# A change to a kernel

A Trainium2 kernel in raw Bass. Each change is traced through the code before it is run; then its result is given, and at the end why.

## The inputs

From the reference program:

~~~python
D_MODEL = 1024
BATCH = 1
SEQ = 128
DEPTH = 2
DEC_BATCH = 1
DEC_SEQ = 128
PAST_LEN = 128
GRID_W = 64
MA_HEADS = 4
MA_DK = 128
MA_DV = 128
MA_CHUNK = 64
NA_HEADS = 8
NA_DH = 64
NA_KR_MAX = 8
NA_KC = 16
NA_QB = 16
NA_KB = NA_QB + NA_KC
CTX_QBLOCK = 128
HG_HEADS = 4
HG_DK = 128
HG_DV = 128
HG_CHUNK = 32
BRANCH_W = 512
MA_W = MA_HEADS * MA_DK
NA_W = NA_HEADS * NA_DH
HG_W = HG_HEADS * HG_DK
N_GROUPS = 4
EXP_PER_GROUP = 4
N_EXPERTS = N_GROUPS * EXP_PER_GROUP
TOP_K_INNER = 2
D_EXPERT = 512
ROPE_BASE = 10000.0
LN_EPS = 1e-5
RMS_EPS = 1e-6
DEEPNORM_ALPHA = (2 * DEPTH) ** 0.25
DEEPNORM_BETA = (8 * DEPTH) ** -0.25
IN_SIZES = (MA_W, MA_W, MA_HEADS * MA_DV, MA_HEADS * MA_DV,
            MA_HEADS, MA_HEADS, MA_HEADS, MA_HEADS,
            NA_W, NA_W, NA_W,
            HG_W, HG_W, HG_W, HG_HEADS * HG_DV, HG_HEADS * HG_DV,
            D_MODEL, D_MODEL, D_MODEL)
N_IN = sum(IN_SIZES)
kernel_name = "hybrid_mlstm_natten_hgrn2_hmoe_diffusion_step"
~~~

The reference program's inputs, by name, type and shape:

~~~text
x_prompt: float32 [1, 128, 1024]
x_sample: float32 [1, 128, 1024]
c: float32 [1, 1024]
cache_na_k: float32 [1, 2, 8, 128, 64]
cache_na_v: float32 [1, 2, 8, 128, 64]
state_mlstm_C: float32 [1, 2, 2, 4, 128, 128]
state_mlstm_n: float32 [1, 2, 2, 4, 128]
state_mlstm_m: float32 [1, 2, 2, 4]
state_hgrn: float32 [1, 2, 2, 4, 128, 128]
c_ctx: float32 [1024]
w_mod: float32 [2, 1024, 6144]
b_mod: float32 [2, 6144]
w_in: float32 [2, 1024, 9232]
b_in: float32 [2, 9232]
mlstm_fbias: float32 [2, 2, 4]
hgrn_lb_logits: float32 [2, 2, 512]
na_rpb: float32 [2, 8, 15, 31]
w_branch: float32 [2, 3, 512, 1024]
w_out: float32 [2, 1024, 1024]
ln_g: float32 [2, 2, 1024]
ln_b: float32 [2, 2, 1024]
w_rg: float32 [2, 1024, 4]
w_re: float32 [2, 1024, 16]
w_e1: float32 [2, 16, 1024, 512]
w_e3: float32 [2, 16, 1024, 512]
w_e2: float32 [2, 16, 512, 1024]
~~~

## The kernel

This version passes the check below. Parts that the changes do not touch are left out, as marked.

~~~python
from contextlib import ExitStack
import numpy as np
import concourse.bass as bass
from concourse import mybir
F32 = mybir.dt.float32
U8 = mybir.dt.uint8
I32 = mybir.dt.int32
ALU = mybir.AluOpType
ACT = mybir.ActivationFunctionType
X = mybir.AxisListType.X
P = 128
D = 1024
DEPTH = 2
G = 2
KT = D // P
W = 512
HEADS = 4
# ... lines 18 to 30 left out
SLOT = KT * W
N_MOD, N_IN, N_BR, N_OUT = 12, 18, 3, 2
MOD_SLOT = list(range(N_MOD))
IN_SLOT = [N_MOD + c for c in range(N_IN)]
FIRST_EXPERT_SLOT = N_MOD + N_IN + N_BR + N_OUT
SLOTS = FIRST_EXPERT_SLOT + 3 * NE
CAP = P // 2
PASSES = G * P // CAP
STEPS = PASSES * NE
assert N_IN % RING == 0
CF_F, CF_B, CQ, CI, AQ, AK, AV, AO, BQ, BK, BV, CG = range(12)
CHUNK_COL = [3600, 4112, 4624, 5136, 0, 512, 1024, 1536, 2064, 2576, 3088, 5648] + [6160 + W * j for j in range(6)]
GATES_COL = 2048
GATE_BUF = [CF_F, CF_B, CQ, CI, AQ, AK]
LEVELS = [64, 32, 16, 8, 4, 2, 1]
# ... lines 46 to 53 stand in the diff
def mod_row(vec, half_, g):
    return 2 * (2 * vec + half_) + g
def ring_order(l):
    order = []
    for c in range(N_IN):
        order.append(("in", l, c))
        if c in MODS_AFTER[l]:
            order.append(("mod",) + MODS_AFTER[l][c])
    order += [("branch", l, b) for b in range(N_BR)] + [("out", l, hf) for hf in range(N_OUT)]
    return [("none", l, i) for i in range(-len(order) % RING)] + order
RING_ORDER = [ring_order(l) for l in range(DEPTH)]
AT = [{item: i for i, item in enumerate(order)} for order in RING_ORDER]
FIRST_EXPERT = [len(order) for order in RING_ORDER]
BASE = [sum(n + PASSES * 3 * NE for n in FIRST_EXPERT[:l]) for l in range(DEPTH)]
AHEAD = 2
RING_BASE = [BASE[l] - AHEAD * l for l in range(DEPTH)]
EMPTY = [sum(item[0] == "none" for item in order) for order in RING_ORDER]
def stream_slot(kind, l, i):
    at = {"mod": MOD_SLOT, "in": IN_SLOT}.get(kind, list(range(N_MOD + N_IN + (N_BR if kind == "out" else 0), SLOTS)))
    return l * SLOTS + at[i]
# ... lines 74 to 79 left out
CONST, N_CONST = fields([("ident", P), ("fold", MROWS), ("tri_f", P), ("tri_b", P), ("rest_f", P), ("rest_b", P),
# ... lines 81 to 83 left out
CONST_EARLY, CONST_USED = CONST["tri_f"][0], CONST["level_f"][0]
LDATA, N_LDATA = fields([("C0", 2 * W), ("S0", 2 * W), ("rpb", 2 * W), ("ck", W), ("cv", W), ("w_gates", KT * MROWS),
                         ("w_route", KT * MROWS), ("b_gates", 16), ("fbias", 8), ("n0", 8), ("m0", 16),
# ... lines 87 to 124 left out
assert max(H_AT + T_AT) < TURN_AT and T_AT[0] <= LB_AT and LB_AT + 4 < H_AT[H_ROUNDS.index(("silu", 0, 0))]
assert all(ready_quarter(12 + j, 0) - 1 > (H_AT[-3] if j < 4 else T_AT[T_ROUNDS.index(("gate", 1, 0))]) for j in range(6))
def build(nc, dram, out):
    ctx = ExitStack()
    with ctx:
        def sb(name, shape, dt=F32):
            return ctx.enter_context(nc.sbuf_tensor(name, shape, dt))
        def sem(name):
            return ctx.enter_context(nc.semaphore(name))
        ring = sb("ring", [P, RING, SLOT])
        bias_ring = sb("bias_ring", [P, RING, W])
        fullest = sb("fullest", [P, 1], I32)
        const = sb("const", [P, CONST_USED])
        ldata = sb("ldata", [P, N_LDATA])
        x = sb("x", [P, G, D])
        hT = sb("hT", [P, KT, G * P])
        ch = sb("ch", [P, G, 12, W])
        values = sb("values", [P, G, HEADS, P + 1])
        spare = sb("spare", [P, 4, W])
        o_norm, lb = spare[:, 0:2, :], spare[:, 2:4, :]
        scT = sb("scT", [P, KT, G])
        scZ = sb("scZ", [P, KT, ZC + MROWS])
        rows = sb("rows", [P, DEPTH, W])
        row_mem = nc.dram_tensor("row_mem", (DEPTH, MROWS * W), F32, kind="Internal").ap()
        mod = sb("mod", [P, DEPTH, 4, MROWS])
# ... lines 150 to 184 left out
        xgT = tbuf[:, 0:2 * W].rearrange("p (k s) -> p k s", k=KT)
# ... lines 186 to 195 left out
        mod_scratch = mod[:, 0, 0, 0:KT * G].rearrange("p (k g) -> p k g", k=KT)
        ahead_slot = [chf[:, 8 * W:8 * W + SLOT], chf[:, 16 * W:16 * W + SLOT]]
        early_slot = [hbuf[:, 0:SLOT], tbuf[:, 0:SLOT], chf[:, 8 * W:8 * W + SLOT], chf[:, 16 * W:16 * W + SLOT]]
        small_at = [0]
        def small(*shape):
            n = int(np.prod(shape))
# ... lines 202 to 204 left out
            if len(shape) == 2:
                v = v.rearrange("p (a b) -> p a b", a=shape[0])
            if len(shape) == 3:
                v = v.rearrange("p (a b c) -> p a b c", a=shape[0], b=shape[1])
# ... lines 209 to 237 left out
        psum = ctx.enter_context(nc.psum_tensor("psum", [P, 8, W], F32))
# ... lines 239 to 244 left out
        def bank(b, n=1):
            return psum[:, b, :] if n == 1 else psum[:, b:b + n, :]
# ... lines 247 to 264 left out
        def c_(name):
            a, n = CONST[name]
            return const[:, a:a + n]
# ... lines 268 to 270 left out
        ident = c_("ident")
# ... lines 272 to 278 left out
        sig = l_("b_rows")
        fold = c_("fold")
        rpb = l_("rpb").rearrange("p (a n) -> p a n", a=2)
        w_gates = l_("w_gates").rearrange("p (k n) -> p k n", k=KT)
        w_route = l_("w_route").rearrange("p (k n) -> p k n", k=KT)
# ... lines 284 to 288 left out
        lb_loaded = sem("lb_loaded")
# ... lines 290 to 293 left out
        ahead_loaded = [sem(f"ahead_loaded{i}") for i in range(AHEAD)]
        slot_loaded = [sem(f"slot_loaded{i}") for i in range(RING)]
        bias_loaded = [sem(f"bias_loaded{i}") for i in range(RING)]
        slot_used = sem("slot_used")
        ln_loaded = sem("ln_loaded")
        silu_c = sem("silu_c")
        exp_c = sem("exp_c")
        lb_max = sem("lb_max")
        lb_exp = sem("lb_exp")
        lb_sum = sem("lb_sum")
        rows_added = sem("rows_added")
        cols_filled = sem("cols_filled")
        x_ready = sem("x_ready")
# ... lines 307 to 312 stand in the diff
        proj_filled = sem("proj_filled")
        proj_read = sem("proj_read")
        sig_exp = sem("sig_exp")
        gates_ready = sem("gates_ready")
        sig_plus = sem("sig_plus")
        h_pe, h_act, h_dve, h_pool = sem("h_pe"), sem("h_act"), sem("h_dve"), sem("h_pool")
        t_pe, t_act, t_dve, t_pool = sem("t_pe"), sem("t_act"), sem("t_dve"), sem("t_pool")
        h_widened = sem("h_widened")
        h_exp = sem("h_exp")
        h_plus = sem("h_plus")
        h_forget = sem("h_forget")
        h_square = sem("h_square")
        t_half = sem("t_half")
# ... lines 326 to 365 left out
        class Chain:
            def __init__(self, eng, s, per, index=0):
                self.eng, self.s, self.per, self.index, self.n = eng, s, per, index, 0
            def __call__(self, ins, alone=None):
                self.n += 1
                ins.then_inc(self.s, 1)
                self.eng.wait_ge(self.s, self.index * self.per + self.n)
                if alone is not None:
                    self.eng.sem_inc(alone, 1)
            def close(self):
                assert self.n <= self.per, (self.s, self.n)
                if self.n < self.per:
                    self.eng.sem_inc(self.s, self.per - self.n)
        def proj(l, c, g):
            return l * (2 * N_IN) + (2 * RING + 2 * c + g + 1)
# ... lines 381 to 387 stand in the diff
            return p * (3 * NE) + e * 3 + (BASE[l] + RING + FIRST_EXPERT[l] + j + 1)
        def ring_e(l, j):
            return (RING_BASE[l] + FIRST_EXPERT[l] - AHEAD + j) % RING
        def arrived_e(l, p, e, j):
            return p * (NE * 16) + e * 16 + ((RING_BASE[l] + FIRST_EXPERT[l] - AHEAD + j) // RING + 1) * 16
        def step(l, p, e):
            return l * STEPS + p * NE + (e + 1)
        def credit(eng, counts):
            for s, per in counts:
                eng.sem_inc(s, per)
        PE_STEP = ((gathered, 1), (sel_turned, 1), (hid_turned, 1), (spread, 4))
        ACT_STEP = ((up_exp, 1), (selT_ready, 1), (hidT_ready, 1), (eout_ready, 1))
# ... lines 400 to 417 left out
        half_before = [sum(N_HALF.get(r[0], 0) for r in T_ROUNDS[:n]) for n in range(NT)]
        halves = sum(N_HALF.get(r[0], 0) for r in T_ROUNDS)
# ... lines 420 to 431 left out
        def _(sp):
            def load(l, i):
# ... lines 434 to 438 left out
                else:
                    sp.dma_start(ring[:, j, :], dram["stream"][stream_slot(kind, item_l, n)]).then_inc(slot_loaded[j], 16)
            def load_early(i):
                m = (EARLY_MOD[0] + EARLY_MOD[1])[i]
                sp.dma_start(early_slot[i], dram["stream"][stream_slot("mod", 0, m)]).then_inc(early_loaded[i], 16)
            def norm_and_gates(l, sub):
                r = mod_row(GATE[sub], 0, 0)
                sp.dma_start(lnb[sub], dram["ln"][l * 2 + sub]).then_inc(ln_loaded, 16)
# ... lines 447 to 449 left out
            def layer_data(l):
                sp.dma_start(ldata[:, :BIG_LDATA], dram["ldata"][l, :, :BIG_LDATA]).then_inc(ldata_loaded, 16)
            def bounds_data():
                sp.dma_start(lb_e, dram["lb_logits"]).then_inc(lb_loaded, 16)
            sp.dma_start(scT[:, :, :], dram["c_cols"]).then_inc(c_loaded, 16)
            load_early(0)
            sp.dma_start(const[:, :CONST_EARLY], dram["const"][:, :CONST_EARLY]).then_inc(ident_loaded, 16)
            sp.wait_ge(rows_zero, 1)
            for l in range(DEPTH):
                sp.dma_start(rows[0:MROWS, l, :], dram["ldata"][l, 0:MROWS, BIG_LDATA:]).then_inc(b_rows_loaded, 16)
            load_early(1)
            sp.dma_start(x[:, :, :], dram["x"]).then_inc(x_loaded, 16)
            for l in range(DEPTH):
                for i, (kind, _, c) in enumerate(RING_ORDER[l]):
                    load(l, i)
                    if kind == "in":
                        sp.wait_ge(proj_read, l * (2 * N_IN) + (2 * c + 2))
                        sp.dma_start(bias_ring[:, c % RING, :], dram["b_in"][l * N_IN + c]).then_inc(bias_loaded[c % RING], 16)
                    if (kind, c, l) == ("in", 0, 0):
                        load_early(2)
                        load_early(3)
                    if (kind, c, l) == ("in", 1, 0):
                        sp.dma_start(const[:, CONST_EARLY:], dram["const"][:, CONST_EARLY:CONST_USED]).then_inc(const_loaded, 16)
                        layer_data(l)
                        sp.wait_ge(early_filled, 2)
                        bounds_data()
                    if (kind, c, l) == ("in", 0, 1):
                        sp.wait_ge(ldata_free, l + 1)
                        layer_data(l)
                        bounds_data()
                    if (kind, c) == ("branch", 0):
                        sp.wait_ge(h_dve, l * NH + NH)
                        sp.wait_ge(h_act, l * NH + NH)
                        sp.wait_ge(h_pool, l * NH + NH)
                        sp.wait_ge(state_stored, l * N_STATE + N_STATE)
                        norm_and_gates(l, 0)
                sp.wait_ge(kv_stored, l * 32 + 32)
# ... lines 487 to 492 stand in the diff
                    r = ring_e(l, j)
                    sp.wait_ge(slot_used, used_e(l, p, e, free))
                    sp.dma_start(ring[:, r, :], dram["stream"][e * 3 + (l * SLOTS + FIRST_EXPERT_SLOT + j)]).then_inc(slot_loaded[r], 16)
                def first_pass():
                    expert_slot(0, 0, 2, 2 - RING - AHEAD)
                    expert_slot(0, 1, 0, 0 - RING - AHEAD)
                    expert_slot(0, 1, 1, 1 - RING - AHEAD)
                    expert_slot(0, 1, 2, 2 - RING)
                    with sp.Fori(2, NE) as e:
                        for j in range(3):
                            expert_slot(0, e, j, j - RING)
                def expert_pass(p):
                    with sp.Fori(0, NE) as e:
                        for j in range(3):
                            expert_slot(p, e, j, j - RING)
                def no_pass():
                    for j in range(3):
# ... lines 510 to 515 stand in the diff
                sp.dma_start(out["y"][g], x[:, g, :]).then_inc(y_stored, 16)
            sp.wait_ge(y_stored, 16 * G)
            sp.wait_ge(kv_stored, 32 * DEPTH)
            sp.wait_ge(state_stored, N_STATE * DEPTH)
            sp.wait_ge(hgrn_stored, 16 * DEPTH)
        @block.tensor
        def _(pe):
            pe.sem_inc(slot_used, RING)
            credit(pe, PE_STEP)
            pe.wait_ge(silu_c, 1)
            def slot(l, *item):
                i = AT[l][item]
                j = (RING_BASE[l] + i) % RING
                pe.wait_ge(slot_loaded[j], arrived(l, i))
                return ring[:, j, :].rearrange("p (k n) -> p k n", k=KT)
            def turn(b, src):
                for j in range(4):
                    mm = pe.transpose(psum[:, b, j * P:(j + 1) * P], src[:, j * P:(j + 1) * P], ident)
# ... lines 534 to 541 left out
            def mod_products(w, m, b, start, stop):
                for k in range(KT):
                    j = k % 4
                    mm = pe.matmul(psum[MROWS * j:MROWS * (j + 1), b, :], scZ[:, k, ZC - 2 * m:ZC - 2 * m + MROWS], w[:, k, :],
                                   start=(start and k < 4), stop=(stop and k >= 4))
                return mm
            def early_mod(part):
                for i in range(2):
                    n = 2 * part + i
                    pe.wait_ge(early_loaded[n], 16)
                    mm = mod_products(early_slot[n].rearrange("p (k n) -> p k n", k=KT), EARLY_MOD[part][i], T, i == 0, i == 1)
                mm.then_inc(early_filled, 1)
                pe.wait_ge(ident_loaded, 16)
                pe.wait_ge(rows_added, part + 1)
                mod_columns([0], T + 1).then_inc(cols_filled, 1)
            def narrow(w, b):
                for k in range(KT):
# ... lines 559 to 565 left out
            def mod_columns(layers, b):
                for l in layers:
                    for j in range(4):
                        at = 4 * (l - layers[0]) + j
                        mm = pe.matmul(psum[:, b, at * MROWS:(at + 1) * MROWS], rows[:, l, j * P:(j + 1) * P], fold,
                                       start=True, stop=True)
                return mm
            for l in range(DEPTH):
# ... lines 574 to 608 left out
                def t_round(n):
# ... lines 610 to 635 left out
                    if kind in ("read_f", "read_b"):
                        d = 0 if kind == "read_f" else 1
                        if (d, g) == (0, 1):
                            for h, hp in enumerate(tiles):
                                pe.matmul(psum[:, T + 1, 304 + 2 * h:306 + 2 * h], qTa[:, hp], l_("n0")[:, h::HEADS], start=True, stop=True)
                        for h, hp in enumerate(tiles):
                            mm = pe.matmul(psum[:, T + h // 2, (h % 2) * (P + 1):(h % 2 + 1) * (P + 1)], em[:, d, hp], values[:, g, h, :],
                                           start=True, stop=True)
                    if kind == "inter":
                        for d in range(2):
                            for h, hp in enumerate(tiles):
                                mm = pe.matmul(psum[:, T + d, hp], qTa[:, hp], C0[:, d, h, :], start=True, stop=True)
                    if kind == "state":
                        for d in range(2):
                            for h, hp in enumerate(tiles):
                                mm = pe.matmul(psum[:, T + d, hp], dg[:, d, hp], values[:, 0, h, 0:P], start=True, stop=True)
# ... lines 652 to 670 left out
                    if kind == "na_out":
                        for j, jp in enumerate(tiles):
# ... lines 673 to 679 left out
                    else:
                        mm.then_inc(t_pe, 1)
                if EMPTY[l]:
                    pe.sem_inc(slot_used, EMPTY[l])
                if l == 0:
                    early_mod(0)
                    pe.wait_ge(x_loaded, 16)
                    for g in range(G):
                        turn_x(l, 0, g, 2 + 2 * g)
                def turn_branch(b):
                    for g in range(G):
                        for k in range(BT):
# ... lines 692 to 700 stand in the diff
                        if part == 0:
                            pe.wait_ge(xt_read, g + 1)
                        else:
                            if g == 0:
                                early_mod(1)
                            pe.wait_ge(*((xt_first, 1) if g else (xt_read_act, 2)))
                    elif part == 0:
                        turn_x(l, 0, g, 2 + 2 * g)
# ... lines 709 to 714 stand in the diff
                        before_first_chunk(q)
                    if q == T_AT[0]:
                        pe.wait_ge(const_loaded, 16)
                        pe.wait_ge(ldata_loaded, l * 16 + 16)
                    in_order(h_round, t_round, q)
                    if q == TURN_AT:
                        pe.wait_ge(h_dve, l * NH + NH)
                        pe.wait_ge(t_dve, l * NT + NT)
                        turn_branch(0)
                        turn_branch(1)
                        pe.wait_ge(rows_added, all_added(l))
                        pe.matmul(psum[0:MROWS, EX, :], fold, rows[:, l, :], start=True, stop=True).then_inc(rows_summed, 1)
                        mod_columns(range(l, DEPTH), EX + 1).then_inc(cols_filled, 1)
                    w = slot(l, "in", l, c)
                    if part == 0 and c:
                        pe.wait_ge(proj_read, proj(l, c - 1, g))
                        if g == 0 and c - 1 in MODS_AFTER[l]:
                            pe.wait_ge(rows_added, added(*MODS_AFTER[l][c - 1]))
                    for k in range(4 * part, 4 * part + 4):
                        mm = pe.matmul(bank(PJ + g), hT[:, k, g * P:(g + 1) * P], w[:, k, :], start=(k == 0), stop=(k == KT - 1))
                    if part:
                        mm.then_inc(slot_used if g else proj_filled, 1)
                    if q % 4 == 3 and c in MODS_AFTER[l]:
                        lm, m = MODS_AFTER[l][c]
                        w = slot(l, "mod", lm, m)
                        pe.wait_ge(proj_read, proj(l, c, 0))
                        mod_products(w, m, PJ, True, True).then_inc(slot_used, 1)
# ... lines 742 to 764 left out
                def out_proj(g, hf):
                    w = slot(l, "out", l, hf)
                    for k in range(KT):
                        mm = pe.matmul(bank(2 * hf + g), hT[:, k, g * P:(g + 1) * P], w[:, k, :],
                                       start=(k == 0), stop=(k == KT - 1))
                    mm.then_inc(slot_used if g else out_filled, 1)
                def route(g):
                    for k in range(KT):
                        mm = pe.matmul(psum[:, 4, 20 * g:20 * g + 20], hT[:, k, g * P:(g + 1) * P], w_route[:, k, 0:20],
                                       start=(k == 0), stop=(k == KT - 1))
                    mm.then_inc(rt_filled, 1)
                def tokens_back(g):
                    for b in range(2):
                        for j in range(4):
                            mm = pe.transpose(psum[:, 2 * b + g, j * P:(j + 1) * P], hT[:, 4 * b + j, g * P:(g + 1) * P], ident)
                        mm.then_inc(h2_turned, 1)
                out_proj(0, 0)
                out_proj(0, 1)
                out_proj(1, 0)
                turn_x(l, 1, 0, 4)
                out_proj(1, 1)
# ... lines 786 to 798 stand in the diff
                pe.matmul(psum[:, T, NE:2 * NE], rest[1], sent[:, 1, :], start=False, stop=True)
                pe.matmul(psum[:, T, 2 * NE:3 * NE], ones, sent[:, 0, :], start=True, stop=False)
                pe.matmul(psum[:, T, 2 * NE:3 * NE], ones, sent[:, 1, :], start=False, stop=True).then_inc(ranked, 1)
                pe.wait_ge(h2_ready, l * 4 + 4)
                w_down = ring[:, ring_e(l, 2), :].rearrange("p (k n) -> p k n", k=BT)
                halves_of = [slice(0, CAP), slice(CAP, P)]
                def gather(n, part, at):
                    pe.wait_ge(pick_ready, n + 2)
                    pe.wait_ge(xg_ready, n + part if at == XG else n)
                    for j in range(4):
                        for g in range(G):
                            mm = pe.matmul(psum[:, at, j * P:(j + 1) * P], h2tok[:, g, (4 * part + j) * P:(4 * part + j + 1) * P],
                                           e_pick[:, g, :], start=(g == 0), stop=(g == G - 1))
                    mm.then_inc(gathered, 1)
                def up(j, p, e, i, ahead=False, rest=None):
                    if ahead:
                        pe.wait_ge(ahead_loaded[j], l * 16 + 16)
                        w_up = ahead_slot[j].rearrange("p (k n) -> p k n", k=KT)
                    else:
                        pe.wait_ge(slot_loaded[ring_e(l, j)], arrived_e(l, p, e + i, j))
                        w_up = ring[:, ring_e(l, j), :].rearrange("p (k n) -> p k n", k=KT)
                    for k in range(KT):
                        if rest is not None and k == KT // 2:
                            pe.wait_ge(xg_ready, rest)
                        for hf in range(2):
                            mm = pe.matmul(psum[halves_of[hf], UP[j], 0:FE // 2], xgT[:, k, halves_of[i]], w_up[:, k, hf * (FE // 2):(hf + 1) * (FE // 2)],
                                           start=(k == 0), stop=(k == KT - 1))
# ... lines 826 to 830 left out
                def pair(p, e, first=False, last=False):
                    for i in range(2):
# ... lines 833 to 838 left out
                        for g in range(G):
                            mm = pe.transpose(psum[:, OUT, g * P:(g + 1) * P], e_sel[:, g, :], ident)
# ... lines 841 to 845 left out
                        for j in range(2):
                            mm = pe.transpose(psum[:, UP[0], j * P:(j + 1) * P], ehid[:, j * P:(j + 1) * P], ident)
# ... lines 848 to 873 left out
                    gather(n, 1, OUT)
                    pe.wait_ge(xg_ready, n + 1)
                    up(0, p, 0, 0, ahead=isinstance(p, int), rest=n + 2)
                    pair(p, 0, first=True)
                    with pe.Fori(2, NE - 3, 2) as e:
                        pair(p, e)
                    n_fullest = fullest_expert(pe, l) if isinstance(p, int) else None
                    pair(p, NE - 2, last=True)
                    return n_fullest
                def no_pass():
                    pe.wait_ge(slot_used, used_e(l, 1, 0, -1))
                    pe.sem_inc(slot_used, (PASSES - 1) * 3 * NE)
# ... lines 886 to 892 stand in the diff
            act.preload_act_table_set("natural_log_exp_and_others")
            act.wait_ge(c_loaded, 16)
            act.activation(mod_scratch, scT[:, :, :], ACT.Exp, scale=-1.0).then_inc(exp_c, 1)
            def modulate(l, sub, g, at, both=1):
                act.wait_ge(mod_ready, l + sub + 1)
                act.wait_ge(xt_filled, l * 8 + (4 * sub + 2 * g + 2))
                for j in range(4):
                    scale, shift = (mod[:, l, j, r:r + 1] for r in (mod_row(SCALE[sub], 1, g), mod_row(SHIFT[sub], 1, g)))
                    ins = act.activation(hT[:, 4 + j, g * P:(g + 1) * P], psum[:, at + 1, j * P:(j + 1) * P], ACT.Identity,
                                         scale=scale, bias=shift)
                ins.then_inc(xt_read_act, both)
            for l in range(DEPTH):
# ... lines 905 to 907 left out
                def h_round(n):
# ... lines 909 to 920 left out
                    elif kind == "turn":
                        act.activation(f_T, bank(EX + 1, 2), ACT.Copy).then_inc(h_forget, 1)
                        act.activation(qk[:, K_F::3, :], bank(EX + 1, 2), ACT.Copy, scale=-1.0, bias=1.0).then_inc(h_act, 1)
                    elif kind == "level":
                        if i < NL:
                            if i:
                                act.wait_ge(h_widened, (l * G + g) * (2 * NL - 2) + 2 * i)
                            act.activation(k_x.rearrange("p (m s n) -> p m s n", s=2, n=1 << i), crossing(K_F, K_B, 1 << i, slice(0, W)),
                                           ACT.Copy).then_inc(h_act, 1)
                        else:
                            act.sem_inc(h_act, 1)
                    elif kind == "keys":
                        act.activation(k_tok, bank(EX, 2), ACT.Copy).then_inc(h_act, 1)
                    elif kind == "out":
                        if g == 0:
                            link(act.activation(h_state, bank(EX, 2), ACT.Copy))
# ... lines 937 to 948 left out
                def t_round(n):
                    kind, g, i = T_ROUNDS[n]
                    act.wait_ge(t_pe, l * NT + (n + 1))
                    if kind == "gates":
                        act.activation(parts, psum[:, T, 0:G * P], ACT.Copy).then_inc(t_act, 1)
# ... lines 954 to 969 left out
                    elif kind == "turn":
                        act.activation(kTa, bank(T + 1), ACT.Copy, scale=QSCALE).then_inc(t_act, 1)
                    elif kind == "state":
                        link(act.activation(em, bank(T, 2), ACT.Copy))
# ... lines 974 to 976 left out
                    elif kind == "norm_state":
                        row = tbuf[0:1, 4 * W:6 * W]
                        link(act.activation(row.rearrange("p (b n) -> p b n", b=2), psum[0:1, T:T + 2, :], ACT.Copy))
# ... lines 980 to 991 left out
                    elif kind == "na_turn":
                        act.activation(na_qT, bank(T), ACT.Copy, scale=NSCALE).then_inc(t_act, 1)
# ... lines 994 to 996 left out
                    elif kind == "na_probs" and g == 1:
                        act.activation(na_pT[:, 1, :], bank(T + 1), ACT.Copy).then_inc(t_act, 1)
                    else:
                        act.sem_inc(t_act, 1)
                def sum_rows():
                    act.wait_ge(rows_summed, l + 1)
                    link(act.activation(row_sum, psum[0:MROWS, EX, :], ACT.Copy), rows_copied)
                    act.dma_start(row_mem[l].rearrange("(r n) -> r n", r=MROWS), row_sum).then_inc(rows_stored, 16)
                def branch_out(b):
# ... lines 1006 to 1008 left out
                    act.activation(tbuf[:, (b % 2) * 1024:(b % 2) * 1024 + 1024].rearrange("p (b n) -> p b n", b=2),
                                   bank(TURNED[b], 2), ACT.Copy).then_inc(br_ready, 1)
                for q in range(QUARTERS):
# ... lines 1012 to 1015 left out
                    if q == LB_AT + 1:
                        act.wait_ge(lb_max, l + 1)
                        act.activation(lb_e, lb_e, ACT.Exp).then_inc(lb_exp, 1)
                    if q == LB_AT + 3:
                        act.wait_ge(lb_sum, l + 1)
                        link(act.activation(lb_m, lb_m, ACT.Ln))
                        act.activation(lb_m, lb_m, ACT.Exp, scale=-1.0).then_inc(lb_exp, 1)
                    in_order(h_round, t_round, q)
                    c, g = q // 4, (q // 2) % 2
                    if q in (4 * BK + 3, 4 * BV + 3):
                        which = "na_k" if c == BK else "na_v"
                        act.wait_ge(proj_read, proj(l, c, 0))
                        act.dma_start(out[which][l].rearrange("h t n -> t h n"),
# ... lines 1029 to 1034 stand in the diff
                        link(act.activation(sig, sig, ACT.Ln))
                        link(act.activation(v, sig, ACT.Exp, scale=-1.0))
                act.sem_inc(gates_ready, 1)
                act.wait_ge(kv_stored, l * 32 + 32)
                branch_out(2)
                for g in range(G):
                    for b in range(2):
                        act.wait_ge(yt_filled, l * 4 + (2 * g + b + 1))
                        act.activation(hT[:, 4 * b:4 * b + 4, g * P:(g + 1) * P],
                                       bank(4 + 2 * g + b).rearrange("p (k n) -> p k n", k=4), ACT.Copy).then_inc(yt_ready, 1)
                def norm_scale(sub, g):
                    act.wait_ge(ln_var, l * 4 + (2 * sub + g + 1))
                    link(act.activation(rstd[:, g, :], rstd[:, g, :], ACT.Ln))
                    act.activation(rstd[:, g, :], rstd[:, g, :], ACT.Exp, scale=-0.5).then_inc(ln_rstd, 1)
                def tokens_back(g):
                    for b in range(2):
                        act.wait_ge(h2_turned, l * 4 + (2 * g + b + 1))
                        act.activation(h2tok[:, g, b * W:(b + 1) * W], bank(2 * b + g), ACT.Copy).then_inc(h2_ready, 1)
# ... lines 1053 to 1058 left out
                for i, v in enumerate((r_d, r_e)):
# ... lines 1060 to 1065 left out
                def pair(p, e, first=False, last=False):
                    for i in range(2):
# ... lines 1068 to 1071 left out
                        act.activation(e_selT[i].rearrange("p g n -> p (g n)"), psum[:, OUT, 0:G * P], ACT.Copy).then_inc(selT_ready, 1)
                        act.wait_ge(hid_turned, n + 1)
                        act.activation(ehidT, psum[:, UP[0], 0:FE // 2], ACT.Copy).then_inc(hidT_ready, 1)
                        act.wait_ge(slot_used, used_e(l, p, e + i, 2))
                        act.wait_ge(spread, n * 4)
                        act.activation(e_out, bank(OUT), ACT.Copy).then_inc(eout_ready, 1)
                        if not (last and i == 1):
                            sigmoid_exp(n + 1, p, e + i + 1)
                def expert_pass(p):
                    act.wait_ge(spread, step(l, p, 0) * 4)
                    sigmoid_exp(step(l, p, 0), p, 0)
                    pair(p, 0, first=True)
                    with act.Fori(2, NE - 3, 2) as e:
                        pair(p, e)
                    n_fullest = fullest_expert(act, l) if isinstance(p, int) else None
                    pair(p, NE - 2, last=True)
                    return n_fullest
                def no_pass():
                    skip(act, l, ACT_STEP)
                further_passes(act, expert_pass(0), expert_pass, no_pass)
                for g in range(G):
# ... lines 1093 to 1098 stand in the diff
            tt, ts, stt = dve.tensor_tensor, dve.tensor_scalar, dve.scalar_tensor_tensor
            dve.sem_inc(ldata_free, 1)
            dve.sem_inc(x_ready, G)
            dve.sem_inc(proj_read, 2 * RING)
            credit(dve, DVE_STEP)
            dve.memset(rows[:, :, :], 0.0).then_inc(rows_zero, 1)
            dve.wait_ge(c_loaded, 16)
            dve.memset(values[:, :, :, P], 1.0)
            dve.memset(scZ[:, :, :], 0.0).then_inc(dve_tick, 1)
            dve.wait_ge(exp_c, 1)
            ts(mod_scratch, mod_scratch, 1.0, None, ALU.add).then_inc(dve_tick, 1)
            dve.wait_ge(dve_tick, 2)
            dve.reciprocal(mod_scratch, mod_scratch).then_inc(dve_tick, 1)
            dve.wait_ge(dve_tick, 3)
            tt(scZ[:, :, ZC:ZC + G], scT[:, :, :], mod_scratch, ALU.mult).then_inc(silu_c, 1)
            for l in range(DEPTH):
                link = Chain(dve, dve_chain, 300, l)
                def columns(b, layers, plus_one):
                    n = len(layers)
                    link(dve.tensor_copy(mod[:, layers[0]:layers[0] + n, :, :],
                                         psum[:, b, 0:4 * n * MROWS].rearrange("p (l j r) -> p l j r", l=n, j=4)))
                    for i, (lm, sub) in enumerate(plus_one):
                        r = mod_row(SCALE[sub], 0, 0)
                        ins = ts(mod[:, lm, :, r:r + 4], mod[:, lm, :, r:r + 4], 1.0, None, ALU.add)
# ... lines 1123 to 1125 left out
                def modulate(l, sub, g, at, b=0):
                    dve.wait_ge(xt_filled, l * 8 + (4 * sub + 2 * g + b + 1))
                    for j in range(4):
                        scale, shift = (mod[:, l, j, r:r + 1] for r in (mod_row(SCALE[sub], b, g), mod_row(SHIFT[sub], b, g)))
                        ins = ts(hT[:, 4 * b + j, g * P:(g + 1) * P], psum[:, at + b, j * P:(j + 1) * P], scale, shift, ALU.mult, ALU.add)
                    ins.then_inc(xt_first if b else xt_read, 1)
                if l == 0:
                    dve.wait_ge(b_rows_loaded, DEPTH * 16)
                    for part in range(2):
                        dve.wait_ge(early_filled, part + 1)
                        if part:
                            dve.wait_ge(rows_added, part)
                        tt(rows[:, 0, :], rows[:, 0, :], bank(T), ALU.add).then_inc(rows_added, 1)
# ... lines 1139 to 1149 left out
                def h_round(n):
# ... lines 1151 to 1166 left out
                    elif kind == "level":
                        if i == 0:
                            tt(heads(att), heads(bank(PP)), over_heads(ident), ALU.mult).then_inc(h_dve, 1)
# ... lines 1170 to 1297 left out
                for q in range(QUARTERS):
# ... lines 1299 to 1316 left out
                    if q % 2:
# ... lines 1318 to 1322 left out
                        if c == AV:
                            ins = tt(values[:, g, :, 0:P], heads(bank(PJ + g)), heads(bias_ring[:, c % RING, :]), ALU.add)
# ... lines 1325 to 1327 left out
                        if g and c in MODS_AFTER[l]:
                            lm, m = MODS_AFTER[l][c]
                            dve.wait_ge(slot_used, used(l, AT[l]["mod", lm, m]))
                            dve.wait_ge(rows_added, added(lm, m) - 1)
                            tt(rows[:, lm, :], rows[:, lm, :], bank(PJ), ALU.add).then_inc(rows_added, 1)
# ... lines 1333 to 1365 left out
                        link(tt(lnt, src, gate_b[sub][:, 2 * hf + g, :], ALU.mult))
                        if sub == 0:
                            link(stt(out=xh, in0=xh, scalar=ALPHA, in1=lnt, op0=ALU.mult, op1=ALU.add))
                        else:
                            link(tt(xh, xh, lnt, ALU.add))
                        link(dve.bn_stats(bn6[:, g, hf, :], xh), dve_tick)
                    link(dve.bn_aggr(bn2[:, g, :], bn6[:, g, :, :].rearrange("p a b -> p (a b)")))
                    ts(rstd[:, g, :], bn2[:, g, 1:2], LN_EPS, None, ALU.add).then_inc(ln_var, 1)
                    link(stt(out=x[:, g, :], in0=x[:, g, :], scalar=bn2[:, g, 0:1], in1=lnb[sub][:, 0, :], op0=ALU.subtract, op1=ALU.mult))
                    dve.wait_ge(ln_rstd, l * 4 + (2 * sub + g + 1))
                    stt(out=x[:, g, :], in0=x[:, g, :], scalar=rstd[:, g, :], in1=lnb[sub][:, 1, :], op0=ALU.mult, op1=ALU.add)\
                        .then_inc(x_ready, 1)
                finish(0, 0)
# ... lines 1379 to 1384 stand in the diff
                    link(dve.tensor_reduce(mx_, val, X, ALU.max))
                    link(tt(sel, val, mx_.unsqueeze(2).to_broadcast([P, G, 4]), ALU.is_equal))
                    link(tt(sel, sel, c_("first").unsqueeze(1).to_broadcast([P, G, 4]), ALU.mult))
                    link(dve.tensor_reduce(r_pre, sel, X, ALU.max))
                    link(tt(sel, sel, r_pre.unsqueeze(2).to_broadcast([P, G, 4]), ALU.is_equal))
                first_max(r_sel, lg[:, :, 0:4], r_mx)
                tt(r_d, lg[:, :, 0:4], r_mx.unsqueeze(2).to_broadcast([P, G, 4]), ALU.subtract).then_inc(rt_half, 1)
                link(tt(r_x, lg[:, :, 4:20].rearrange("p g (a b) -> p g a b", a=4), r_sel.unsqueeze(3).to_broadcast([P, G, 4, 4]), ALU.mult))
                link(dve.tensor_reduce(r_le, r_x.rearrange("p g a b -> p g b a"), X, ALU.add))
                first_max(r_o1, r_le, r_m1)
                link(stt(out=r_le, in0=r_o1, scalar=NEG, in1=r_le, op0=ALU.mult, op1=ALU.add))
                first_max(r_o2, r_le, r_m2)
                link(tt(r_in, r_o1, r_o2, ALU.add))
# ... lines 1398 to 1477 left out
                def next_pass(p):
# ... lines 1479 to 1481 left out
                    for i, (g, cols, src) in enumerate(parts):
# ... lines 1483 to 1502 left out
        def _(pool):
            tt = pool.tensor_tensor
            pool.wait_ge(const_loaded, 16)
            for l in range(DEPTH):
# ... lines 1507 to 1526 left out
                def diagonal(v, g):
                    for d in range(2):
                        ins = tt(heads(dg[:, d, :]), over_heads(ident), over_cols(v[:, d, g, :]), ALU.mult)
# ... lines 1530 to 1557 left out
                        ins.then_inc(t_pool, 1)
                    elif kind == "read_b" and g == 0:
                        pool.sem_inc(pool_tick, 1)
                        link(pool.tensor_scalar(ws, ws, QSCALE, None, ALU.mult))
                        for d in range(2):
                            ins = tt(heads(dg[:, d, :]), heads(ch[:, 0, AK, :]), over_cols(ws[:, d, :]), ALU.mult)
                        ins.then_inc(t_pool, 1)
                    else:
                        pool.sem_inc(t_pool, 1)
                for q in range(QUARTERS):
                    in_order(h_round, t_round, q)
                    c, g = q // 4, (q // 2) % 2
                    if q % 2 and c >= 12:
# ... lines 1571 to 1576 stand in the diff
    c = np.zeros((P, N_CONST), np.float32)
    def put(name, v):
        a, n = CONST[name]
        c[:, a:a + n] = np.asarray(v, np.float32).reshape(P, n)
    row, col = i[:, None], i[None, :]
    put("ident", row == col)
    put("ones", np.ones((P, 1)))
    put("tri_f", row <= col)
    put("tri_b", row >= col)
    put("rest_f", row > col)
    put("rest_b", row < col)
    put("below", np.where(col <= row, 0.0, NEG))
    put("above", np.where(col >= row, 0.0, NEG))
    lv = np.zeros((2, P, NL, P), np.float32)
    masks = np.zeros((P, NL, P), np.uint8)
    for n, h in enumerate(LEVELS):
# ... lines 1593 to 1596 left out
        same = row // (2 * h) == col // (2 * h)
# ... lines 1598 to 1604 left out
    for a, pos in enumerate((i // GRID_W, i % GRID_W)):
# ... lines 1606 to 1622 left out
def kernel(**inputs):
# ... lines 1624 to 1628 left out
    def padded(w):
        return np.concatenate([w, np.zeros((D, MROWS - w.shape[1]), np.float32)], 1)
    def rep(a):
        return np.broadcast_to(a.reshape(1, -1), (P, a.size))
    stream = np.zeros((DEPTH, SLOTS, P, SLOT), np.float32)
# ... lines 1634 to 1637 left out
    for l in range(DEPTH):
        for c in range(N_MOD):
            stream[l, MOD_SLOT[c]] = tiles(v["w_mod"][l][:, c * W:(c + 1) * W], KT)
        for c in range(N_IN):
            cols = slice(CHUNK_COL[c], CHUNK_COL[c] + W)
            stream[l, IN_SLOT[c]] = tiles(v["w_in"][l][:, cols], KT)
            b_in[l, c] = rep(v["b_in"][l, cols])
        for b in range(N_BR):
            stream[l, N_MOD + N_IN + b] = tiles(v["w_branch"][l, b], BT)
        for b in range(N_OUT):
            stream[l, N_MOD + N_IN + N_BR + b] = tiles(v["w_out"][l][:, b * W:(b + 1) * W], KT)
        for e in range(NE):
            stream[l, FIRST_EXPERT_SLOT + 3 * e] = tiles(v["w_e1"][l, e], KT)
            stream[l, FIRST_EXPERT_SLOT + 3 * e + 1] = tiles(v["w_e3"][l, e], KT)
            stream[l, FIRST_EXPERT_SLOT + 3 * e + 2] = tiles(v["w_e2"][l, e], BT)
        def put(name, a):
            at, n = LDATA[name]
            ldata[l, :a.shape[0], at:at + n] = a.reshape(a.shape[0], n)
# ... lines 1656 to 1663 left out
        put("w_gates", tiles(padded(v["w_in"][l][:, gates]), KT))
        put("w_route", tiles(padded(np.concatenate([v["w_rg"][l], v["w_re"][l]], 1)), KT))
# ... lines 1666 to 1672 left out
        b_rows[:2 * N_MOD] = np.repeat(v["b_mod"][l].reshape(N_MOD, W), G, axis=0)
# ... lines 1674 to 1680 left out
    const = constants()
    arrays = {
        "const": const,
        "x": np.stack([v["x_prompt"][0], v["x_sample"][0]], 1),
        "c_cols": np.stack([v["c_ctx"].reshape(KT, P), v["c"][0].reshape(KT, P)], 2).transpose(1, 0, 2),
        "stream": stream.reshape(DEPTH * SLOTS, P, SLOT),
# ... lines 1687 to 1695 left out
    dram = {k[3:]: nc.dram_tensor(k, a.shape, mybir.dt.from_np(a.dtype), kind="ExternalInput").ap() for k, a in arrays.items()}
    out = {k: nc.dram_tensor(f"out_{k}", s, F32, kind="ExternalOutput").ap() for k, s in outs.items()}
    build(nc, dram, out)
    r = run_bass_kernel_spmd(nc, [arrays], core_ids=[0]).results[0]
    r = {k: r[f"out_{k}"] for k in outs}
    return (r["y"][0][None], r["y"][1][None], r["na_k"][None], r["na_v"][None], r["C"][None],
            r["n"].reshape(1, DEPTH, 2, HEADS, DK), r["m"][None], r["hgrn"][None])
~~~

## The check

Each version is built for the chip and then run in the instruction-level simulator with its race detector on. The run must end, and the outputs must be finite and agree with the reference within bounds. A version can fail by a data race, a semaphore race, a deadlock, NaN or inf, wrong values, a read of memory that it has not written, or a refusal by the build. The simulator fills memory that was never written with NaN and refuses most reads of bytes that still belong to an earlier tile.

## Change 1, to the kernel above

~~~diff
--- before.py
+++ after.py
@@ -46,8 +46,10 @@
 NL = len(LEVELS)
 EARLY_MOD = [[0, 2], [1, 3]]
 MODS_AFTER = [dict(zip([2, 3, 5, 6, 7, 9, 10, 11, 13, 14, 15, 16], [(0, m) for m in range(4, N_MOD)] + [(1, m) for m in range(4)])),
-              dict(zip([2, 4, 6, 8, 10, 12, 14, 16], [(1, m) for m in range(4, N_MOD)]))]
-MOD_ADDS = [(0, m) for m in EARLY_MOD] + [(l, [m]) for after in MODS_AFTER for l, m in after.values()]
+              dict(zip([2, 5, 8, 11, 14], [(1, m) for m in range(7, N_MOD)]))]
+ROUTER_MOD, LAYER_MODS = 4, [5, 6]
+MOD_ADDS = [(0, m) for m in EARLY_MOD] + [(l, [m]) for l, m in MODS_AFTER[0].values()] \
+    + [(1, [ROUTER_MOD]), (1, LAYER_MODS)] + [(l, [m]) for l, m in MODS_AFTER[1].values()]
 MROWS = 32
 ZC = 2 * (N_MOD - 1)
 SHIFT, SCALE, GATE = (0, 3), (1, 4), (2, 5)
@@ -307,6 +309,9 @@
         xt_filled = sem("xt_filled")
         xt_read, xt_read_act = sem("xt_read"), sem("xt_read_act")
         mod_ready = sem("mod_ready")
+        router_mod_loaded, router_mod_filled = sem("router_mod_loaded"), sem("router_mod_filled")
+        layer_mods_loaded = [sem(f"layer_mods_loaded{i}") for i in range(2)]
+        layer_mods_filled, layer_mods_copied = sem("layer_mods_filled"), sem("layer_mods_copied")
         rows_summed = sem("rows_summed")
         rows_copied = sem("rows_copied")
         rows_stored = sem("rows_stored")
@@ -381,7 +386,7 @@
         def added(l, m):
             return MOD_ADDS.index((l, [m])) + 1
         def all_added(l):
-            return 2 + sum(len(after) for after in MODS_AFTER[:l + 1])
+            return 2 + len(MODS_AFTER[0]) if l == 0 else len(MOD_ADDS)
         def used(l, i):
             return BASE[l] + (RING + i + 1)
         def used_e(l, p, e, j):
@@ -487,6 +492,8 @@
                 sp.wait_ge(br_added, l * 12 + 12)
                 for j in range(AHEAD):
                     sp.dma_start(ahead_slot[j], dram["stream"][l * SLOTS + FIRST_EXPERT_SLOT + j]).then_inc(ahead_loaded[j], 16)
+                if l + 1 < DEPTH:
+                    sp.dma_start(early_slot[1], dram["stream"][stream_slot("mod", l + 1, ROUTER_MOD)]).then_inc(router_mod_loaded, 16)
                 sp.wait_ge(yt_ready, l * 4 + 4)
                 norm_and_gates(l, 1)
                 def expert_slot(p, e, j, free):
@@ -510,6 +517,9 @@
                         sp.wait_ge(slot_loaded[ring_e(l, j)], arrived_e(l, 1, -1, j))
                         sp.sem_inc(slot_loaded[ring_e(l, j)], (PASSES - 1) * 16 * NE)
                 first_pass()
+                if l + 1 < DEPTH:
+                    for j, m in enumerate(LAYER_MODS):
+                        sp.dma_start(ahead_slot[j], dram["stream"][stream_slot("mod", l + 1, m)]).then_inc(layer_mods_loaded[j], 16)
                 further_passes(sp, fullest_expert(sp, l), expert_pass, no_pass)
             for g in range(G):
                 sp.wait_ge(x_ready, 4 * DEPTH + g + 1)
@@ -692,9 +702,9 @@
                             mm = pe.transpose(psum[:, TURNED[b] + k // 2, (k % 2) * 256 + g * P:(k % 2) * 256 + (g + 1) * P],
                                               ch[:, g, BRANCH[b], k * P:(k + 1) * P], ident)
                     mm.then_inc(br_turned, 1)
-                def hold_clock(n):
+                def hold_clock(n, out_=bank(5)):
                     for _ in range(n):
-                        pe.matmul(bank(5), ident, const[:, 0:W], start=True, stop=True)
+                        pe.matmul(out_, ident, const[:, 0:out_.shape[-1]], start=True, stop=True)
                 def before_first_chunk(q):
                     g, part = q // 2, q % 2
                     if l == 0:
@@ -709,6 +719,8 @@
                         if g == 0:
                             hold_clock(2)
                         x_turned(l, 0, g)
+                        if g == 1:
+                            pe.wait_ge(layer_mods_copied, 1)
                 for q in ([0, 2, 1, 3] if l == 0 else [0, 1, 2, 3]) + list(range(4, QUARTERS)):
                     c, g, part = q // 4, (q // 2) % 2, q % 2
                     if c == 0:
@@ -786,13 +798,18 @@
                 x_turned(l, 1, 0)
                 route(0)
                 tokens_back(0)
-                hold_clock(3)
+                if l + 1 < DEPTH:
+                    hold_clock(1)
+                    pe.wait_ge(router_mod_loaded, 16)
+                    mod_products(early_slot[1].rearrange("p (k n) -> p k n", k=KT), ROUTER_MOD, 5, True, True).then_inc(router_mod_filled, 1)
+                else:
+                    hold_clock(3)
                 turn_x(l, 1, 1, 6)
-                hold_clock(2)
+                hold_clock(4, psum[:, 4, W // 2:W])
                 x_turned(l, 1, 1)
                 route(1)
                 tokens_back(1)
-                hold_clock(5)
+                hold_clock(5, bank(7))
                 pe.wait_ge(sent_ready, l + 1)
                 pe.matmul(psum[:, T, 0:NE], rest[1], sent[:, 0, :], start=True, stop=True)
                 pe.matmul(psum[:, T, NE:2 * NE], ones, sent[:, 0, :], start=True, stop=False)
@@ -886,7 +903,12 @@
                     skip(pe, l, PE_STEP)
                 further_passes(pe, expert_pass(0), expert_pass, no_pass)
                 if l + 1 < DEPTH:
-                    hold_clock(6)
+                    hold_clock(1)
+                    for j, m in enumerate(LAYER_MODS):
+                        pe.wait_ge(layer_mods_loaded[j], 16)
+                        mm = mod_products(ahead_slot[j].rearrange("p (k n) -> p k n", k=KT), m, 1, j == 0, j == 1)
+                    mm.then_inc(layer_mods_filled, 1)
+                    hold_clock(1)
         @block.scalar
         def _(act):
             credit(act, ACT_STEP)
@@ -1029,6 +1051,8 @@
                                       ch[:, 0, c, :].rearrange("p (h n) -> p h n", h=NAH)).then_inc(kv_stored, 16)
                     if q % 2 and c >= 12:
                         act.wait_ge(proj_read, proj(l, c, g))
+                        if (l, c, g) == (1, 12, 0):
+                            act.wait_ge(rows_added, MOD_ADDS.index((1, LAYER_MODS)) + 1)
                         v = ch[:, g, GATE_BUF[c - 12], :]
                         act.activation(sig, v, ACT.Exp, scale=-1.0).then_inc(sig_exp, 1)
                         act.wait_ge(sig_plus, l * 12 + ((c - 12) * 2 + g + 1))
@@ -1093,6 +1117,9 @@
                     norm_scale(1, g)
                     if l + 1 < DEPTH:
                         modulate(l + 1, 0, g, 2 + 2 * g)
+                        if g == 0:
+                            act.wait_ge(layer_mods_filled, 1)
+                            act.activation(sig, bank(1), ACT.Copy).then_inc(layer_mods_copied, 1)
                 link.close()
         @block.vector
         def _(dve):
@@ -1379,6 +1406,10 @@
                 modulate(l, 1, 0, 4)
                 finish(0, 1)
                 modulate(l, 1, 1, 6)
+                if l + 1 < DEPTH:
+                    dve.wait_ge(router_mod_filled, 1)
+                    dve.wait_ge(rows_added, added(l + 1, ROUTER_MOD) - 1)
+                    tt(rows[:, l + 1, :], rows[:, l + 1, :], bank(5), ALU.add).then_inc(rows_added, 1)
                 dve.wait_ge(rt_filled, l * G + G)
                 link(dve.tensor_copy(lg.rearrange("p g n -> p (g n)"), psum[:, 4, 0:G * 20]))
                 def first_max(sel, val, mx_):
@@ -1571,6 +1602,10 @@
                         pool.wait_ge(sig_exp, l * 12 + ((c - 12) * 2 + g + 1))
                         pool.sem_inc(pool_tick, 1)
                         pool.tensor_scalar(sig, sig, 1.0, LN_MAX, ALU.add, ALU.min).then_inc(sig_plus, 1)
+                if l + 1 < DEPTH:
+                    pool.wait_ge(layer_mods_copied, 1)
+                    pool.wait_ge(rows_added, MOD_ADDS.index((1, LAYER_MODS)))
+                    tt(rows[:, l + 1, :], rows[:, l + 1, :], sig, ALU.add).then_inc(rows_added, 1)
                 link.close()
 def constants():
     i = np.arange(P)
~~~

### Trace

1. Hunks in the diff's order.
   - Constants: `MODS_AFTER[1]` becomes chunks 2, 5, 8, 11, 14 for m 7 to 11, and `MOD_ADDS` gains `(1,[4])` and `(1,[5,6])`.
   - Five semaphores are added.
   - `all_added` changes.
   - SP loads mod 4 of layer 1 into `early_slot[1]` (`tbuf`).
   - SP loads mods 5 and 6 into `ahead_slot` after `first_pass()`.
   - `hold_clock` takes an output argument.
   - PE waits `layer_mods_copied` before the first g=1 chunk.
   - PE multiplies the router mod into bank 5, and later holds move to half of bank 4 and to bank 7.
   - PE multiplies mods 5 and 6 into bank 1 after the experts.
   - ACT waits `rows_added` before its first `sig` write of layer 1.
   - ACT copies bank 1 to `sig`.
   - DVE adds bank 5 to `rows`.
   - Pool adds `sig` to `rows`.

2. Counts of `MOD_ADDS`. There are 2 early entries, then 12 from `MODS_AFTER[0]` (m 4 to 11 of layer 0, m 0 to 3 of layer 1), so 14. The router entry has index 14 and `added` 15. The layer pair has index 15 and count 16. The five layer-1 entries give 17 to 21. `all_added(0)` is 2+12 = 14 and `all_added(1)` is 21. Mods 0 to 11 of layer 1 each appear once: 0-3, 4, 5+6, 7-11.

3. Does layer 1 need mods 4 to 6 before they are added? `mod_row` gives vectors of two halves: shift m 0,1; scale 2,3; gate 4,5; the second sublayer uses 6 to 11. The `modulate(l+1,0,...)` calls need only 0 to 3, whose columns come from `mod_columns(range(l, DEPTH), ...)` at 14 adds. The gates and second-sublayer columns come at layer 1's `TURN_AT`, after 21. Values are complete.

4. Can `rows_added` be met by the wrong increment, now that Pool also increments it? DVE's router add waits `added-1` = 14 and makes 15. Pool waits index 15 and makes 16. DVE's next add is (1,7), waits 17-1 = 16 and makes 17. Each writer waits for the previous one, so the count is a strict sequence. ACT's wait for 16 can be passed only after Pool's add. PE's waits at 14, 17 and up to 21 fall in the same sequence.

5. Ring arithmetic. Layer 1's order has 18+5+3+2 = 28 items, formerly 31. `ring_order` pads to a multiple of RING, and `BASE`, `EMPTY`, `FIRST_EXPERT` and `RING_BASE` are computed from that. PE credits `EMPTY[l]`. The removed mod items leave both `RING_ORDER` and the PE branch `c in MODS_AFTER[l]`. The loader's body is left out, but the numbers it uses are derived.

6. Router load into `tbuf[:,0:SLOT]`. SP has waited `br_added` to l*12+12, so the branch products have been read from PSUM and their PE reads of `tbuf` are over; the t rounds precede the branches. PE waits `router_mod_loaded` 16 before `mod_products`. Afterwards `xgT` shares `tbuf[:,0:2W]`, but its writers follow `gathered`, set by a later PE matmul. The Trainium skill's TensorE page states that MATMULs complete in program order, so this reuse is ordered. Whether `lnt`, `h2tok` or `lnb[1]` lies in `tbuf` is in left-out lines.

7. Bank 5. Among its earlier users is `turn_x(l,1,0,4)` (banks 4 and 5), read by DVE and ACT; `x_turned(l,1,0)` and `route(0)` come before the product, and `route(0)` needs every hT part. Between `router_mod_filled` and DVE's add, could PE hit bank 5? The old holds did; the new ones use bank 4 columns 256 to 511, then bank 7. Gathers wait `pick_ready`, which DVE gives after its add.

8. Bank 4 hold. It has start=True, so by the skill's PSUM page it clears bits but not data over the bank. `route(0)` has finished its eight matmuls in columns 0 to 19, and `route(1)` restarts in 20 to 39. DVE copies `lg` only after `rt_filled` for both. Bank 4's modulate reader has finished by step 7. Bank 7 is held after `x_turned(l,1,1)` and `route(1)`, so its ACT reader is finished too.

9. Layer mods load. The target `ahead_slot` was read by expert 0 of pass 0. The last `expert_slot(0, 15, 2, 2-RING)` waits a `slot_used` value many experts past that, so the write follows those reads. Further passes use `ahead=isinstance(p,int)`, false for a loop register, so they do not read it. Layer 1's `ch` writes depend on projections issued after the product. Other uses of this `chf` range during experts are not visible.

10. Bank 1 after the experts. The products accumulate over j=0 and 1, with start only for j=0, k<4, once per quadrant, and stop in j=1: `early_mod`'s form. Could an expert accumulator for g=1 still sit in bank 1, unread by `finish(1,1)`? `UP`, `OUT` and the spread banks are left out. The printed lines show no such use, so no conflict follows. On the other side, bank `PJ+1` for layer 1's q=2 is guarded by `pe.wait_ge(layer_mods_copied, 1)`, placed before that matmul.

11. Cycle check. PE: load wait, products, `layer_mods_filled`, `turn_x` g=0, chunk g=0, `x_turned` g=1, wait copied. ACT: `modulate` g=0 needs the g=0 turn, then the copy needs `layer_mods_filled`, both earlier on PE. DVE's `finish(1,1)` waits `ln_rstd` for g=1, which ACT gives after the copy without needing PE. SP issues the loads before `further_passes`. Nothing closes a ring.

12. `sig`. It is the `b_rows` field of `ldata`; `layer_data` loads only `:BIG_LDATA`, so layer 1's reload does not cover it. Layer 0's Pool writes to it were followed by ACT's own Ln and Exp, so its use had ended. Pool reads it after `layer_mods_copied`; ACT's next write at (1,12,0) waits 16. Pool touches only SBUF, as the hardware needs.

13. `rows[:,1,:]` written by DVE at 15: the earlier PE read in `mod_columns` at layer 0's `TURN_AT` is behind `cols_filled`, which precedes the columns DVE used for `modulate`. PE's next read waits 21. Closed.

14. Weighing: every count, handoff and reuse that can be traced closes. The riskiest accesses are bank 1 right after the experts and the early `tbuf` load. The first has its later reuse closed by `pe.wait_ge(layer_mods_copied, 1)`, the second follows the `br_added` wait. Their unseen aliases leave some chance of a data race. The forecast is a pass.

Verdict before the run: it passes the check (chance of passing: 70 in 100).

### Result

The version failed with a data race.

~~~text
RaceCondition: Single-core race (core 0)
WRITE(ch) without proper synchronization with prior op WRITE(ch) that updates layer_mods_loaded1 to 16, but this WRITE only waited on layer_mods_loaded1 >= 0. Both are SDMA packets (numbered per (queue, engine) ring, over the whole run, in the order their producers registered them): prior is packets on HWDGE queue of SP (qSPDynamicHW) engines 0,1,2,3,4,5,6,7,8,9,10,11,12,13,14,15 (#119 on engine 0); current is packets on HWDGE queue of SP (qSPDynamicHW) engines 0,1,2,3,4,5,6,7,8,9,10,11,12,13,14,15 (#123 on engine 0): same ring (engine 0), but no packet from #119 up to (not including) #123 car [cut]
Prior Instruction I-236 :  SP DMACopy out=[dt.float32@ch_set+8192:[[12288, 128], [1, 4096]]] in=[dt.float32@in_stream_set+46661632:[[4096, 128], [1, 4096]]] queue=qSPDynamicHW mode=Copy oob_is_err=True cce_op=AluOpType.bypass single_packet=False ant_dge_precooked=True  update:S[layer_mods_loaded1]+=16
Current Instruction I-318 :  SP DMACopy out=[dt.float32@ch_set+10240:[[12288, 128], [1, 2048]]] in=[dt.float32@in_lb_logits_set:[[2048, 128], [1, 2048]]] queue=qSPDynamicHW mode=Copy oob_is_err=True cce_op=AluOpType.bypass single_packet=False ant_dge_precooked=True  update:S[lb_loaded]+=16
~~~

## Trying a fix

The message sets the prior write, `ch` elements 8192 to 12287 of each partition, against the current one, 10240 to 12287. The first is mod 6 into `ahead_slot[1]`, `chf` from 16*W for SLOT = 8*W; the second is `bounds_data()` into `lb_e`, 20*W to 24*W. The ring detail is cut. In layer 1 SP waits only for `ldata_free` before `bounds_data()`, which says nothing of the new load. Change 1's loop over `LAYER_MODS` set this off. The repair must put both the load's landing and PE's reads before the bounds. `layer_mods_filled` covers both, since PE waits for `layer_mods_loaded` before `mod_products`; `layer_mods_loaded[1]` alone would leave the reads open. Layer 0 already guards the same overlap with `early_filled`. Layer 1 needs its like.

~~~diff
--- before.py
+++ after.py
@@ -482,4 +482,5 @@
                         sp.wait_ge(ldata_free, l + 1)
                         layer_data(l)
+                        sp.wait_ge(layer_mods_filled, 1)
                         bounds_data()
                     if (kind, c) == ("branch", 0):
~~~

The wait follows PE's last product, which itself follows both loads, so write against write and write against read are both ordered. PE reaches that product after the experts and needs nothing SP issues behind the wait, so no ring of waits forms. The block runs only for layer 1, and the semaphore reaches 1 once. The remaining risk is a hidden second fault: bank 1 or another `ch` alias near the end of the experts, whose users are in left-out lines. Chance of passing: 77 in 100.

The patched version passed the check.

The run confirms that the wait removes the race and brings no deadlock; it was not run on a chip. The patch cures the fault. "SP waits only for `ldata_free`" is too narrow: the `slot_used` wait of `load`, whose body is left out, and the `proj_read` wait come first, though by the message neither covers the new load. No run tested bank 1 alone.

## Why change 1 failed

The Trainium skill's DMA page gives the deciding rule: two DMAs are not ordered in their writes by sharing one queue, which is not a substitute for a wait; the page has the second issued behind a wait on the first one's completion semaphore, and the patch's wait rests on it through PE. A chip could be harmed too: bounds could replace mod 6 weights before the matmul, or weights could land over the bounds.

In the earlier kernel, PE waited `ahead_loaded` for expert 0's weights, and SP's later expert `slot_used` waits followed those reads.

The trace in hindsight. Step 9 went wrong: "Layer 1's `ch` writes depend on projections issued after the product." It counted only engine writes and never asked where SP's layer-1 DMAs land. Step 12 looked at `layer_data` but not at the `bounds_data()` on the next line.

The definition of `lb_e` is left out, but printed lines hint at the alias. Layer 0 has `sp.wait_ge(early_filled, 2)` just before `bounds_data()`, and that count covers `early_slot[2]` and `early_slot[3]`, the same views of `chf` as `ahead_slot[0]` and `ahead_slot[1]`.

Step 14 treated the `ahead_slot` reuse as closed on the strength of step 9. It named `layer_mods_copied` as closing the bank 1 risk, but that wait stands on PE and does not hold SP's `bounds_data()`. It also ranked bank 1 and the `tbuf` load as the riskiest accesses, while the race lay in the second `ahead_slot` load.

Step 11's finding of no cycle is borne out by the patched version, which keeps every wait of change 1, adds one and ran to its end. The failing run stopped at the race and shows nothing on this point.

Step 1 also miscounts: the diff adds six semaphores, since `layer_mods_loaded` is a list of two. The slip has no part in the failure.

To carry over. When a change loads new data into a reused SBUF view, follow every later DMA into that buffer, from the same queue or another, as well as the engine writes. A wait that guards a load in one layer and is missing from the same load in the next layer is a hint of an alias to test.
